# A change to a kernel

A Trainium2 kernel in Tile for eight cores. Each change is traced through the code before it is run; then its result is given, and at the end why.

## The inputs

From the reference program:

~~~python
D_MODEL = 2048
BATCH = 1
SEQ = 256
DEPTH = 2
D_MIX = D_MODEL
N_GROUPS = 4
GROUP_W = D_MIX // N_GROUPS
HEAD_DIM = 128
N_HEADS = GROUP_W // HEAD_DIM
DIFF_QK_DIM = HEAD_DIM // 2
MOBA_BLOCK = 256
MOBA_TOPK = 3
MOBA_Q_CHUNK = 64
GLA_DK = HEAD_DIM // 2
GLA_DV = HEAD_DIM
GLA_RANK = 16
GLA_TAU = 16.0
GLA_CHUNK = 64
Q_BLOCK = 128
ROPE_THETA = 500000.0
ROPE_FRACTION = 4
RMS_EPS = 1e-6
FOX_F_BIAS_CENTER = 3.0
SEGMENTS = (
    ("fox_q", GROUP_W), ("fox_k", GROUP_W), ("fox_v", GROUP_W),
    ("fox_f", N_HEADS), ("fox_g", GROUP_W),
    ("diff_q", GROUP_W), ("diff_k", GROUP_W), ("diff_v", GROUP_W), ("diff_g", GROUP_W),
    ("moba_q", GROUP_W), ("moba_k", GROUP_W), ("moba_v", GROUP_W), ("moba_g", GROUP_W),
    ("gla_q", N_HEADS * GLA_DK), ("gla_k", N_HEADS * GLA_DK), ("gla_v", N_HEADS * GLA_DV),
    ("gla_a", GLA_RANK), ("gla_g", GROUP_W),
)
D_IN = sum(w for _, w in SEGMENTS)
kernel_name = "hymba_fox_diff_moba_gla_block"
def setup_float32(seed: int = 0) -> dict:
    key = jax.random.key(0)
    ks = jax.random.split(key, 11)
    f32 = jnp.float32
    nrm = jax.random.normal
    x = nrm(ks[0], (BATCH, SEQ, D_MODEL), f32)
    norm_g = 1.0 + 0.02 * nrm(ks[1], (DEPTH, D_MODEL), f32)
    w_in = nrm(ks[2], (DEPTH, D_MODEL, D_IN), f32) * D_MODEL ** -0.5
    fox_fb = FOX_F_BIAS_CENTER + 0.1 * nrm(ks[3], (DEPTH, N_HEADS), f32)
    diff_lam = 0.1 * nrm(ks[4], (DEPTH, 4, DIFF_QK_DIM), f32)
    diff_norm_g = 1.0 + 0.02 * nrm(ks[5], (DEPTH, HEAD_DIM), f32)
    gla_wa2 = nrm(ks[6], (DEPTH, GLA_RANK, N_HEADS * GLA_DK), f32) * GLA_RANK ** -0.5
    gla_ba = 0.1 * nrm(ks[7], (DEPTH, N_HEADS * GLA_DK), f32)
    gla_norm_g = 1.0 + 0.02 * nrm(ks[8], (DEPTH, GLA_DV), f32)
    w_out = nrm(ks[9], (DEPTH, D_MIX, D_MODEL), f32) * D_MIX ** -0.5
    final_norm_g = 1.0 + 0.02 * nrm(ks[10], (D_MODEL,), f32)
    return {"x": x, "norm_g": norm_g, "w_in": w_in, "fox_fb": fox_fb, "diff_lam": diff_lam,
            "diff_norm_g": diff_norm_g, "gla_wa2": gla_wa2, "gla_ba": gla_ba,
            "gla_norm_g": gla_norm_g, "w_out": w_out, "final_norm_g": final_norm_g}
def setup_float32(seed=0):
    import zlib
    import numpy as np
    out = dict(_drawn_inputs(seed))
    spreads = {}
    factors = {'fox_fb': 54.248,
     'diff_norm_g': 8.0,
     'gla_ba': 3.264,
     'gla_norm_g': 7.087,
     'final_norm_g': 8.205}
    for name, (base, spread) in spreads.items():
        noise = np.random.default_rng([zlib.crc32(name.encode()), seed]).standard_normal(out[name].shape)
        drawn = base * np.exp(spread * noise) if base else spread * noise
        out[name] = jnp.asarray(drawn.astype(out[name].dtype))
    for name, factor in factors.items():
        out[name] = (out[name] * factor).astype(out[name].dtype)
    return out
def setup_inputs():
    return {k: jnp.asarray(v).astype(jnp.bfloat16) for k, v in setup_float32(0).items()}
~~~

## The kernel

This version passes the check below. Parts that the changes do not touch are left out, as marked.

~~~python
import math
import numpy as np
import concourse.bass as bass
from concourse import mybir
AF = mybir.ActivationFunctionType
OP = mybir.AluOpType
AX = mybir.AxisListType
BF = mybir.dt.bfloat16
F32 = mybir.dt.float32
D = 2048
SEQ = 256
EPS = 1e-6
NEG = -1e30
SIG_FLOOR = -44.0
DIFF, FOX, MOBA, GLA = range(4)
SLOT_ROWS = (2, 3, 0, 1, 4, 5, 6, 7)
def input_shard_spec():
    return {}
def _bf16(a):
    import ml_dtypes
    return np.ascontiguousarray(a).astype(ml_dtypes.bfloat16)
def _rope_tables(width, rot, groups):
# ... lines 23 to 29 left out
    for g in range(groups):
# ... lines 31 to 35 left out
        for i in range(half):
            r[o + half + i, o + i] = 1.0
            r[o + i, o + half + i] = 1.0
    return c, s, r
def kernel(tc, ins, outs):
    nc = tc.nc
# ... lines 42 to 48 left out
    mc, ms, mr = _rope_tables(128, 32, 1)
# ... lines 50 to 58 left out
    with tc.sbuf_pool(name="per", bufs=1) as per, tc.sbuf_pool(name="wk", bufs=1) as wk, \
            tc.sbuf_pool(name="wk2", bufs=2) as wk2, tc.psum_pool(name="pp", bufs=8) as pp, \
            tc.manual_schedule(engines={mybir.EngineType.PE, mybir.EngineType.Activation, mybir.EngineType.DVE, mybir.EngineType.SP}):
        def P(shape, dt, name):
            return per.tile(shape, dt, name=name, tag=name)
        def W(shape, dt, name):
            return wk.tile(shape, dt, name=name, tag=name)
        def W2(shape, dt, name):
            return wk2.tile(shape, dt, name=name, tag=name)
        def PS():
            return pp.tile([128, 512], F32, name="bank", tag="bank")
        def PSB():
            return pp.tile([128, 1024], BF, name="bank", tag="bank")
        warm = P([128, 512], BF, "warm")
        nc.vector.memset(warm[:], 0.0)
        ones_b = P([128, 128], BF, "ones_b")
# ... lines 75 to 77 left out
        epst = P([128, 1], F32, "epst")
# ... lines 79 to 82 left out
        ident = P([128, 128], BF, "ident")
# ... lines 84 to 104 left out
        nc.scalar.preload_act_table_set("natural_log_exp_and_others")
        def keep_warm(n, width=512):
            ps = PS()
            for _ in range(n):
                nc.tensor.matmul(ps[:, 0:width], lhsT=warm[:, 0:128], rhs=warm[:, 0:width], start=True, stop=True)
# ... lines 110 to 112 left out
        def load_w(l, seg, p):
            src, n = segs[seg]
            rows = w_in[l, :, :].rearrange("(two k p) c -> p k two c", p=128, two=2) if l == 0 else w_in[l, :, :].rearrange("(k two p) c -> p k two c", p=128, two=2)
            return nc.sync.dma_start(out=wt[l][seg, p][:], in_=rows[:, :, p, bass.ds(src, n)])
        def load_wo(l, p):
            return nc.sync.dma_start(out=wo[l][p][:], in_=w_out[l, :, :].rearrange("(k two p) c -> p k two c", p=128, two=2)[:, :, p, bass.ds(pid * 256, 256)])
# ... lines 119 to 139 left out
        par2 = P([8, 128], BF, "par2")
# ... lines 141 to 144 left out
        lamt = P([128, 2, 4, 64], BF, "lamt")
        nc.gpsimd.dma_start(out=lamt[:], in_=ins["diff_lam"][:, :, :].partition_broadcast(128))
        fbt = P([128, 2, 2], BF, "fbt")
# ... lines 148 to 180 left out
        def x_squares(hf):
            for i in range(2 * hf, 2 * hf + 2):
                nc.scalar.activation(junk[:, 0, :], xs[i][:, 0, :], AF.Square, accum_out=ssp[:, 0, i:i + 1])
                nc.vector.scalar_tensor_tensor(junk[:, 1, :], xs[i][:, 1, :], 1.0, xs[i][:, 1, :], OP.mult, OP.mult, accum_out=ssp[:, 1, i:i + 1])
            if hf == 1:
                nc.vector.tensor_reduce(ss0[:], ssp[:], AX.X, OP.add)
        x_half(0)
        x_squares(0)
        def rstd_of(dst, src, n):
            tmp = W2(list(dst.shape), F32, f"rs_ln{dst.shape[1]}")
            nc.scalar.activation(tmp[:], src, AF.Ln, bias=epst[0:dst.shape[0], :], scale=1.0 / n)
            nc.scalar.activation(dst, tmp[:], AF.Exp, scale=-0.5)
        rst = P([128, 2], F32, "rst")
        rbc = P([128, SEQ], F32, "rbc")
        csr = P([128, 2, SEQ], BF, "csr")
        dgr = P([128, 2, 128], F32, "rs_diag")
        def row_stats(ss):
            rstd_of(rst[:], ss, D)
            for a in range(2):
                nc.vector.tensor_scalar(dgr[:, a, :], ident_f[:], rst[:, a:a + 1], None, OP.mult)
        def row_bcast():
            ps = PS()
            nc.tensor.matmul(ps[:, 0:256], lhsT=ones_f[:, 0:128], rhs=dgr[:].rearrange("p a b -> p (a b)"), start=True, stop=True)
            return ps
        def rope_tab():
            nc.vector.tensor_tensor(csr[:], typt[:].rearrange("p (a b) -> p a b", a=2), rbc[:].unsqueeze(1).to_broadcast([128, 2, SEQ]), OP.mult)
        lam = P([128, 2], F32, "lam")
        lp = P([128, 2, 2, 64], F32, "lp")
        lsum = P([128, 4], F32, "lsum")
        fb = P([128, 2, 2], F32, "fb")
        parx = P([128, 8], F32, "parx")
        ng = P([128, 4], F32, "ng")
        def params():
            nc.vector.tensor_copy(fb[:], fbt[:])
            nc.vector.tensor_tensor(lp[:], lamt[:, :, 0::2, :], lamt[:, :, 1::2, :], OP.mult)
            nc.vector.tensor_reduce(lsum[:], lp[:].rearrange("p a b c -> p (a b) c"), AX.X, OP.add)
            nc.scalar.activation(lsum[:], lsum[:], AF.Exp)
            pst = PSB()
            nc.tensor.transpose(pst[:, 0:8], par2[:], ident[0:8, 0:8])
            nc.vector.tensor_copy(parx[:], pst[:, 0:8])
            for l in range(2):
                li = 0.8 - 0.6 * math.exp(-0.3 * l)
                nc.vector.tensor_tensor(lam[:, l:l + 1], lsum[:, 2 * l + 1:2 * l + 2], lsum[:, 2 * l:2 * l + 1], OP.subtract)
                nc.vector.tensor_scalar(lam[:, l:l + 1], lam[:, l:l + 1], -li, None, OP.add)
                nc.vector.tensor_scalar(ng[:, l:l + 1], parx[:, 2 + l:3 + l], 1.0 - li, None, OP.mult)
            nc.vector.tensor_copy(ng[:, 2:4], parx[:, 4:6])
        mix = [[P([128, SEQ], BF, f"mix{l}{h}") for h in range(2)] for l in range(2)]
        def layer(l, xt):
            w = wt[l]
            rb2 = rbc[:].unsqueeze(1).to_broadcast([128, 2, SEQ])
            v2 = lambda ap: ap.rearrange("p (a b) -> p a b", a=2)
            first = l == 0
            def proj(s, n=2, ps=None, ph=(0, 1)):
                ps = PS() if ps is None else ps
                for p in ph:
                    for h in range(n):
                        for i in range(8):
                            nc.tensor.matmul(ps[:, h * 256:(h + 1) * 256], lhsT=w[s, p][:, i, h * 128:(h + 1) * 128], rhs=xt(i, p),
                                             start=(p == 0 and i == 0 and h == 0), stop=(p == 1 and i == 7), skip_group_check=True)
                return ps
            def proj_h(s, h, ps=None, ph=(0, 1)):
                ps = PS() if ps is None else ps
                for p in ph:
                    for i in range(8):
                        nc.tensor.matmul(ps[:, 0:256], lhsT=w[s, p][:, i, h * 128:(h + 1) * 128], rhs=xt(i, p), start=(p == 0 and i == 0), stop=(p == 1 and i == 7))
                return ps
            pq_ = proj("q", ph=(0,))
            if first:
                x_half(1)
                x_squares(1)
            proj("q", ps=pq_, ph=(1,))
            row_stats((ss0 if first else ss1)[:])
            pk_ = proj("k", ph=(0,))
            rps = row_bcast()
            if first:
                params()
            proj("k", ps=pk_, ph=(1,))
            def proj_e(n):
                ps = PS()
                for p in range(2):
                    for a in range(2):
                        for i in range(8):
                            nc.tensor.matmul(ps[:, a * 16:a * 16 + n], lhsT=xt(i, p)[:, a * 128:(a + 1) * 128], rhs=w["e", p][:, i, 0:n],
                                             start=(p == 0 and i == 0 and a == 0), stop=(p == 1 and i == 7), skip_group_check=True)
                return ps
            def proj_v(a, ps=None, ph=(0, 1)):
                ps = PS() if ps is None else ps
                for p in ph:
                    for i in range(8):
                        nc.tensor.matmul(ps[:, 0:256], lhsT=xt(i, p)[:, a * 128:(a + 1) * 128], rhs=w["v", p][:, i, :], start=(p == 0 and i == 0), stop=(p == 1 and i == 7))
                return ps
            def evac_v(ps, a):
                va = W([128, 256], BF, f"vs{a}")
                nc.vector.tensor_scalar(va[:], ps[:, 0:256], rst[:, a:a + 1], None, OP.mult)
                return va
            def gate_g(ps, h):
                g = W([128, SEQ], BF, f"g{h}")
                nc.vector.tensor_tensor(g[:], ps[:, 0:256], rbc[:], OP.mult)
                gc = W([128, SEQ], BF, f"gc{h}")
                nc.vector.tensor_scalar(gc[:], g[:], SIG_FLOOR, None, OP.max)
                return g, gc
            def gate_s(gg, h):
                s = W([128, SEQ], F32, f"gs{h}")
                nc.scalar.activation(s[:], gg[1][:], AF.Exp, scale=-1.0)
                nc.scalar.activation(s[:], s[:], AF.Ln, bias=1.0)
                nc.scalar.activation(gg[1][:], s[:], AF.Exp, scale=-1.0)
            def gate_m(gg, h, ngc):
                gt = W([128, SEQ], BF, f"gate{h}")
                if ngc is not None:
                    nc.vector.scalar_tensor_tensor(gt[:], gg[0][:], ngc, gg[1][:], OP.mult, OP.mult)
                else:
                    nc.vector.tensor_tensor(gt[:], gg[0][:], gg[1][:], OP.mult)
                return gt
            def pv(vs, pt, h):
                o = PS()
                nc.tensor.matmul(o[:, 0:256], lhsT=vs[0][:, h * 128:(h + 1) * 128], rhs=pt[:, 0:256], start=True, stop=False)
                nc.tensor.matmul(o[:, 128:256], lhsT=vs[1][:, h * 128:(h + 1) * 128], rhs=pt[:, 256:384], start=False, stop=True)
                return o
            def mean_sq(o):
                sq = W2([128, SEQ], BF, "sq")
                nc.scalar.activation(sq[:], o[:, 0:256], AF.Square)
                m = PS()
                nc.tensor.matmul(m[:, 0:256], lhsT=ones_b[:], rhs=sq[:], start=True, stop=True)
                return m
            def inv_rms(m):
                r = W2([128, SEQ], BF, "rn")
                rstd_of(r[:], m[:, 0:256], 128)
                return r
            def rope_raw(ps, scale):
                raw = W2([128, 512], BF, "raw")
                nc.scalar.activation(raw[:], ps[:], AF.Copy, scale=scale)
                return raw
            def rope_apply(raw, name):
                pr = PS()
                nc.tensor.matmul(pr[:], lhsT=rot, rhs=raw[:], start=True, stop=True)
                t1 = W2([128, 2, SEQ], BF, "t1")
                t2 = W2([128, 2, SEQ], BF, "t2")
                nc.vector.tensor_tensor(t1[:], v2(raw[:]), csr[:, 0, :].unsqueeze(1).to_broadcast([128, 2, SEQ]), OP.mult)
                nc.vector.tensor_tensor(t2[:], v2(pr[:]), csr[:, 1, :].unsqueeze(1).to_broadcast([128, 2, SEQ]), OP.mult)
                q = W([128, 2, SEQ], BF, name)
                nc.vector.tensor_tensor(q[:], t1[:], t2[:], OP.add)
                return q
            def scores(pairs, bias):
                ss = [PS() for _ in pairs]
                for s in ss:
                    nc.tensor.matmul(s[:, 0:128], lhsT=ident[:], rhs=mask, start=True, stop=False, skip_group_check=True)
                    nc.tensor.matmul(s[:, 256:384], lhsT=ident[:], rhs=mask, start=False, stop=False, skip_group_check=True)
                for s, (qh, kh) in zip(ss, pairs):
                    nc.tensor.matmul(s[:, 0:128], lhsT=qh[:, 0:128], rhs=kh[:, 0:128], start=False, stop=bias is None, skip_group_check=True)
                    nc.tensor.matmul(s[:, 128:384], lhsT=qh[:, 128:256], rhs=kh[:, 0:256], start=False, stop=bias is None, skip_group_check=True)
                if bias is not None:
                    for i, s in enumerate(ss):
                        nc.tensor.matmul(s[:, 0:128], lhsT=bias[0][i], rhs=bias[1][:, 0:128], start=False, stop=True, skip_group_check=True)
                        nc.tensor.matmul(s[:, 128:384], lhsT=bias[0][i], rhs=bias[1], start=False, stop=True, skip_group_check=True)
                return ss
            def negmax(s, tag):
                nm = W([128, 2], F32, f"nm{tag}")
                nc.vector.tensor_reduce(nm[:, 0:1], s[:, 0:128], AX.X, OP.max, negate=True)
                nc.vector.tensor_reduce(nm[:, 1:2], s[:, 128:384], AX.X, OP.max, negate=True)
                return nm
            def expo(s, nm, tag):
                p = W([128, 384], BF, f"p{tag}")
                sm = W([128, 2], F32, f"sm{tag}")
                nc.scalar.activation(p[:, 0:128], s[:, 0:128], AF.Exp, bias=nm[:, 0:1], accum_out=sm[:, 0:1])
                nc.scalar.activation(p[:, 128:384], s[:, 128:384], AF.Exp, bias=nm[:, 1:2], accum_out=sm[:, 1:2])
                return p, sm
            def diag(sm, tag, neglam=None):
                rs = W([128, 2], F32, f"rs{tag}")
                nc.vector.reciprocal(rs[:], sm[:])
                dg = W([128, 2, 128], BF, f"dg{tag}")
                for a in range(2):
                    if neglam is None:
                        nc.vector.tensor_scalar(dg[:, a, :], ident[:], rs[:, a:a + 1], None, OP.mult)
                    else:
                        nc.vector.tensor_scalar(dg[:, a, :], ident[:], rs[:, a:a + 1], neglam, OP.mult, OP.mult)
                return dg
            def transposed(pairs, h):
                ps = PS()
                for blk, (lo, a) in enumerate(((0, 0), (128, 1), (256, 1))):
                    for i, (p, dg) in enumerate(pairs):
                        nc.tensor.matmul(ps[:, blk * 128:(blk + 1) * 128], lhsT=p[:, lo:lo + 128], rhs=dg[:, a, :], start=(i == 0), stop=(i == len(pairs) - 1))
                pt = W([128, 384], BF, f"pt{h}")
                nc.scalar.activation(pt[:], ps[:, 0:384], AF.Copy)
                return pt
            for arm in tc.Switch(typ, 4):
                nc.vector.tensor_copy(rbc[:], rps[:, 0:256])
                if arm == GLA:
                    aps_ = proj_e(16)
                    ab = W([128, 2, 16], BF, "ab")
                    for a in range(2):
                        nc.vector.tensor_scalar(ab[:, a, :], aps_[:, a * 16:(a + 1) * 16], rst[:, a:a + 1], None, OP.mult)
                    aps = PSB()
                    for a in range(2):
                        nc.tensor.transpose(aps[0:16, a * 128:(a + 1) * 128], ab[:, a, :], ident[:])
                    aT = W([16, SEQ], BF, "aT")
                    nc.vector.tensor_copy(aT[:], aps[0:16, 0:256])
                    lps = PS()
                    nc.tensor.matmul(lps[:, 0:256], lhsT=wa2[:, l, :], rhs=aT[:], start=True, stop=True)
                    z = W([128, SEQ], F32, "gz")
                    nc.vector.tensor_scalar(z[:], lps[:, 0:256], parx[:, 6 + l:7 + l], None, OP.add)
                    za = W([128, SEQ], F32, "gza")
                    nc.scalar.activation(za[:], z[:], AF.Abs)
                    nc.scalar.activation(za[:], za[:], AF.Exp, scale=-1.0)
                    nc.scalar.activation(za[:], za[:], AF.Ln, bias=1.0)
                    qs = W([128, SEQ], F32, "gq")
                    nc.vector.scalar_tensor_tensor(qs[:], pq_[:, 0:256], 64 ** -0.5, rbc[:], OP.mult, OP.mult)
                    ks = W([128, SEQ], F32, "gk")
                    nc.vector.tensor_tensor(ks[:], pk_[:, 0:256], rbc[:], OP.mult)
                    g0 = proj_h("g", 0)
                    ls = W([128, SEQ], F32, "gls")
                    nc.vector.scalar_tensor_tensor(ls[:], z[:], 0.0, za[:], OP.min, OP.subtract)
                    cu = W([128, SEQ], F32, "gcu")
                    nc.vector.tensor_tensor_scan(cu[:], ones_f[:], ls[:], 0.0, OP.mult, OP.add)
                    dq = W([128, SEQ], F32, "gdq")
                    dk = W([128, 768], F32, "gdk")
                    kt = W([128, 768], BF, "gkt")
                    offs = (0, 128, 256, 512)
                    for b in range(4):
                        n = 128 if b < 2 else 256
                        rf = cu[:, 64 * b + 31:64 * b + 32]
                        nc.vector.tensor_scalar(dq[:, 64 * b:64 * b + 64], cu[:, 64 * b:64 * b + 64], rf, 1280.0, OP.subtract, OP.min)
                        nc.vector.tensor_scalar(dk[:, offs[b]:offs[b] + n], cu[:, 0:n], rf, -1280.0, OP.subtract, OP.max)
                    nc.scalar.activation(dq[:], dq[:], AF.Exp, scale=1.0 / 16.0)
                    nc.scalar.activation(dk[:], dk[:], AF.Exp, scale=-1.0 / 16.0)
                    gg0 = gate_g(g0, 0)
                    qt = W([128, SEQ], BF, "gqt")
                    nc.vector.tensor_tensor(qt[:], qs[:], dq[:], OP.mult)
                    nc.vector.tensor_tensor(v2(kt[:, 0:256]), v2(dk[:, 0:256]), ks[:, 0:128].unsqueeze(1).to_broadcast([128, 2, 128]), OP.mult)
                    nc.vector.tensor_tensor(v2(kt[:, 256:768]), v2(dk[:, 256:768]), ks[:].unsqueeze(1).to_broadcast([128, 2, 256]), OP.mult)
                    gate_s(gg0, 0)
                    vp0 = proj_v(0)
                    vs = [evac_v(vp0, 0)]
                    vp1 = proj_v(1)
                    vs.append(evac_v(vp1, 1))
                    g1 = proj_h("g", 1, ph=(0,))
                    tri16 = typt[:, 0:128].bitcast(mybir.dt.int32)
                    pts, sps = [], []
                    for h in range(2):
                        r = slice(64 * h, 64 * h + 64)
                        s = PS()
                        for b in range(4):
                            nc.tensor.matmul(s[:, 64 * b:64 * b + 64], lhsT=kt[r, offs[b]:offs[b] + 128], rhs=qt[r, 64 * b:64 * b + 64], start=True, stop=True)
                            if b >= 2:
                                c0 = 256 + 64 * (b - 2)
                                nc.tensor.matmul(s[:, c0:c0 + 64], lhsT=kt[r, offs[b] + 128:offs[b] + 256], rhs=qt[r, 64 * b:64 * b + 64], start=True, stop=True)
                        sps.append(s)
                    proj_h("g", 1, g1, ph=(1,))
                    for h, s in enumerate(sps):
                        pt = W([128, 384], BF, f"pt{h}")
                        nc.gpsimd.memset(pt[:], 0.0)
                        nc.vector.copy_predicated(pt[:, 0:128], tri16, s[:, 0:128])
                        nc.scalar.activation(pt[:, 128:256], s[:, 128:256], AF.Copy)
                        nc.vector.copy_predicated(pt[:, 256:384], tri16, s[:, 256:384])
                        pts.append(pt)
                    ngc = ng[:, 2 + l:3 + l]
                    gt0 = gate_m(gg0, 0, ngc)
                    os_ = [pv(vs, pts[h], h) for h in range(2)]
                    ms = [mean_sq(o) for o in os_]
                    keep_warm(6)
                    gg1 = gate_g(g1, 1)
                    tmp0 = W([128, SEQ], BF, "onum0")
                    nc.vector.tensor_tensor(tmp0[:], os_[0][:, 0:256], gt0[:], OP.mult)
                    r0 = inv_rms(ms[0])
                    nc.vector.tensor_tensor(mix[l][0][:], tmp0[:], r0[:], OP.mult)
                    gate_s(gg1, 1)
                    r1 = inv_rms(ms[1])
                    tmp1 = W([128, SEQ], BF, "onum1")
                    nc.vector.tensor_tensor(tmp1[:], os_[1][:, 0:256], r1[:], OP.mult)
                    gt1 = gate_m(gg1, 1, ngc)
                    nc.vector.tensor_tensor(mix[l][1][:], tmp1[:], gt1[:], OP.mult)
                    continue
                bias = None
                if arm == FOX:
                    fps = proj_e(2)
                    q = W([128, 2, SEQ], BF, "qs")
                    nc.vector.scalar_tensor_tensor(q[:], v2(pq_[:]), 128 ** -0.5, rb2, OP.mult, OP.mult)
                    z = W([128, 2, 2], F32, "z")
                    for a in range(2):
                        nc.vector.scalar_tensor_tensor(z[:, a, :], fps[:, a * 16:a * 16 + 2], rst[:, a:a + 1], fb[:, l, :], OP.mult, OP.add)
                    k = W([128, 2, SEQ], BF, "ks")
                    nc.vector.tensor_tensor(k[:], v2(pk_[:]), rb2, OP.mult)
                    za = W([128, 2, 2], F32, "za")
                    nc.scalar.activation(za[:], z[:], AF.Abs)
                    nc.scalar.activation(za[:], za[:], AF.Exp, scale=-1.0)
                    nc.scalar.activation(za[:], za[:], AF.Ln, bias=1.0)
                    lf = W([128, 2, 2], F32, "lf")
                    nc.vector.scalar_tensor_tensor(lf[:], z[:], 0.0, za[:], OP.min, OP.subtract)
                    g0 = proj_h("g", 0)
                    cps = PS()
                    for a in range(2):
                        nc.tensor.matmul(cps[0:2, 0:256], lhsT=lf[:, a, :], rhs=typt[:, a * 256:(a + 1) * 256], start=(a == 0), stop=(a == 1))
                    cn = W([2, 256], F32, "cn")
                    nc.vector.tensor_scalar(cn[:], cps[0:2, 0:256], -1.0, None, OP.mult)
                    bias = ([selt[:, h, :] for h in range(2)], cn[:])
                    vp0 = proj_v(0, ph=(0,))
                else:
                    rope_tab()
                    rq = rope_raw(pq_, 64 ** -0.5 if arm == DIFF else 128 ** -0.5)
                    rk = rope_raw(pk_, 1.0)
                    g0 = proj_h("g", 0, ph=(0,))
                    q = rope_apply(rq, "qs")
                    k = rope_apply(rk, "ks")
                    proj_h("g", 0, g0, ph=(1,))
                    vp0 = proj_v(0, ph=(0,))
                gg0 = gate_g(g0, 0)
                gate_s(gg0, 0)
                if arm == DIFF:
                    prs = [(q[64 * j:64 * j + 64, h, :], k[64 * j:64 * j + 64, h, :]) for h in range(2) for j in range(2)]
                    tags = ("00", "01", "10", "11")
                else:
                    prs = [(q[:, h, :], k[:, h, :]) for h in range(2)]
                    tags = ("0", "1")
                sc = scores(prs, bias)
                proj_v(0, vp0, ph=(1,))
                nl = lam[:, l:l + 1]
                vs, pts = [], []
                nms = [negmax(s, t) for s, t in zip(sc, tags)]
                pr = [expo(s, m, t) for s, m, t in zip(sc, nms, tags)]
                vs.append(evac_v(vp0, 0))
                def dia(i):
                    return diag(pr[i][1], tags[i], nl if arm == DIFF and i % 2 else None)
                ngc = ng[:, l:l + 1] if arm == DIFF else None
                if arm == DIFF:
                    dgs = [dia(0), dia(1)]
                    vp1 = proj_v(1)
                    pts.append(transposed([(pr[0][0], dgs[0]), (pr[1][0], dgs[1])], 0))
                    dgs += [dia(2), dia(3)]
                    vs.append(evac_v(vp1, 1))
                    g1 = proj_h("g", 1, ph=(0,))
                    pts.append(transposed([(pr[2][0], dgs[2]), (pr[3][0], dgs[3])], 1))
                    os_ = [pv(vs, pts[0], 0)]
                    proj_h("g", 1, g1, ph=(1,))
                    os_.append(pv(vs, pts[1], 1))
                    ms = [mean_sq(o) for o in os_]
                    keep_warm(6)
                    gt0 = gate_m(gg0, 0, ngc)
                    tmp0 = W([128, SEQ], BF, "onum0")
                    nc.vector.tensor_tensor(tmp0[:], os_[0][:, 0:256], gt0[:], OP.mult)
                    r0 = inv_rms(ms[0])
                    gg1 = gate_g(g1, 1)
                    nc.vector.tensor_tensor(mix[l][0][:], tmp0[:], r0[:], OP.mult)
                    gate_s(gg1, 1)
                    r1 = inv_rms(ms[1])
                    gt1 = gate_m(gg1, 1, ngc)
                    tmp1 = W([128, SEQ], BF, "onum1")
                    nc.vector.tensor_tensor(tmp1[:], os_[1][:, 0:256], gt1[:], OP.mult)
                    nc.vector.tensor_tensor(mix[l][1][:], tmp1[:], r1[:], OP.mult)
                else:
                    dgs = [dia(0), dia(1)]
                    vp1 = proj_v(1)
                    vs.append(evac_v(vp1, 1))
                    gt0 = gate_m(gg0, 0, ngc)
                    g1 = proj_h("g", 1, ph=(0,))
                    for h in range(2):
                        pts.append(transposed([(pr[h][0], dgs[h])], h))
                    o0 = pv(vs, pts[0], 0)
                    nc.vector.tensor_tensor(mix[l][0][:], o0[:, 0:256], gt0[:], OP.mult)
                    proj_h("g", 1, g1, ph=(1,))
                    o1 = pv(vs, pts[1], 1)
                    keep_warm(6)
                    gg1 = gate_g(g1, 1)
                    gate_s(gg1, 1)
                    gt1 = gate_m(gg1, 1, None)
                    nc.vector.tensor_tensor(mix[l][1][:], o1[:, 0:256], gt1[:], OP.mult)
        groups = [list(range(8))]
        SYNC = mybir.DependencyInfo(mybir.DependencyClass.Sync, mybir.DependencyReason.DATA)
        def after(load, trig):
            tc.add_manual_dep(load.ins, trig.ins.name, SYNC, reason="weights behind the exchange")
        def gather_mix(l):
            ma = [per.tile([128, 8, SEQ], BF, name=f"mall{l}{h}", tag=f"mall{h}") for h in range(2)]
            with tc.collective(replica_groups=groups, shared_outs=[m[:] for m in ma], sems=2) as cc:
                for h in range(2):
                    inc = cc.remote_dma_broadcast_einops(ma[h][:], mix[l][h][:], remote_sem=cc.sems[h], repeat="R p f -> S p R f")
                trig = cc.last_trigger
                for h in range(2):
                    cc.wait_inc(cc.sems[h], inc, acquire=[ma[h][:]])
            return ma, trig
        layer(0, lambda i, p: xT[4 * p + i // 2][:, i % 2, :])
        ma, trig = gather_mix(0)
# ... lines 560 to 565 left out
        with tc.collective(replica_groups=groups, shared_outs=[xall[0][:], xall[1][:], ssall[:]], sems=3) as cc:
            pos = [PS() for m in range(2)]
            for m in range(2):
                for a in range(2):
# ... lines 570 to 598 left out
        ma, _ = gather_mix(1)
# ... lines 600 to 631 left out
~~~

## The check

Each version is built for the chip and then run in the instruction-level simulator with its race detector on. The run must end, and the outputs must be finite and agree with the reference within bounds. A version can fail by a data race, a semaphore race, a deadlock, NaN or inf, wrong values, a read of memory that it has not written, or a refusal by the build. The simulator fills memory that was never written with NaN and refuses most reads of bytes that still belong to an earlier tile. Tile gives a tile its slot at its first write; tiles of one tag take their slots in the order in which the code first writes them, while other ready work may be reordered; a deadlock over slots is found when the kernel is built.

## Change 1, to the kernel above

~~~diff
--- before.py
+++ after.py
@@ -12,6 +12,7 @@
 EPS = 1e-6
 NEG = -1e30
 SIG_FLOOR = -44.0
+LOGSIG_FLOOR = -80.0
 DIFF, FOX, MOBA, GLA = range(4)
 SLOT_ROWS = (2, 3, 0, 1, 4, 5, 6, 7)
 def input_shard_spec():
@@ -210,20 +211,21 @@
         fb = P([128, 2, 2], F32, "fb")
         parx = P([128, 8], F32, "parx")
         ng = P([128, 4], F32, "ng")
-        def params():
-            nc.vector.tensor_copy(fb[:], fbt[:])
-            nc.vector.tensor_tensor(lp[:], lamt[:, :, 0::2, :], lamt[:, :, 1::2, :], OP.mult)
-            nc.vector.tensor_reduce(lsum[:], lp[:].rearrange("p a b c -> p (a b) c"), AX.X, OP.add)
-            nc.scalar.activation(lsum[:], lsum[:], AF.Exp)
-            pst = PSB()
-            nc.tensor.transpose(pst[:, 0:8], par2[:], ident[0:8, 0:8])
-            nc.vector.tensor_copy(parx[:], pst[:, 0:8])
-            for l in range(2):
-                li = 0.8 - 0.6 * math.exp(-0.3 * l)
-                nc.vector.tensor_tensor(lam[:, l:l + 1], lsum[:, 2 * l + 1:2 * l + 2], lsum[:, 2 * l:2 * l + 1], OP.subtract)
-                nc.vector.tensor_scalar(lam[:, l:l + 1], lam[:, l:l + 1], -li, None, OP.add)
-                nc.vector.tensor_scalar(ng[:, l:l + 1], parx[:, 2 + l:3 + l], 1.0 - li, None, OP.mult)
-            nc.vector.tensor_copy(ng[:, 2:4], parx[:, 4:6])
+        def params(arm, ps):
+            nc.vector.tensor_copy(parx[:], ps[:, 256:264])
+            if arm == FOX:
+                nc.vector.tensor_copy(fb[:], fbt[:])
+            if arm == GLA:
+                nc.vector.tensor_copy(ng[:, 2:4], parx[:, 4:6])
+            if arm == DIFF:
+                nc.vector.tensor_tensor(lp[:], lamt[:, :, 0::2, :], lamt[:, :, 1::2, :], OP.mult)
+                nc.vector.tensor_reduce(lsum[:], lp[:].rearrange("p a b c -> p (a b) c"), AX.X, OP.add)
+                nc.scalar.activation(lsum[:], lsum[:], AF.Exp)
+                for l in range(2):
+                    li = 0.8 - 0.6 * math.exp(-0.3 * l)
+                    nc.vector.tensor_tensor(lam[:, l:l + 1], lsum[:, 2 * l + 1:2 * l + 2], lsum[:, 2 * l:2 * l + 1], OP.subtract)
+                    nc.vector.tensor_scalar(lam[:, l:l + 1], lam[:, l:l + 1], -li, None, OP.add)
+                    nc.vector.tensor_scalar(ng[:, l:l + 1], parx[:, 2 + l:3 + l], 1.0 - li, None, OP.mult)
         mix = [[P([128, SEQ], BF, f"mix{l}{h}") for h in range(2)] for l in range(2)]
         def layer(l, xt):
             w = wt[l]
@@ -253,7 +255,7 @@
             pk_ = proj("k", ph=(0,))
             rps = row_bcast()
             if first:
-                params()
+                nc.tensor.matmul(rps[:, 256:264], lhsT=par2[:], rhs=ident[0:8, 0:8], start=False, stop=True, skip_group_check=True)
             proj("k", ps=pk_, ph=(1,))
             def proj_e(n):
                 ps = PS()
@@ -269,6 +271,17 @@
                     for i in range(8):
                         nc.tensor.matmul(ps[:, 0:256], lhsT=xt(i, p)[:, a * 128:(a + 1) * 128], rhs=w["v", p][:, i, :], start=(p == 0 and i == 0), stop=(p == 1 and i == 7))
                 return ps
+            def steps(s, h, ps):
+                for p in range(2):
+                    for i in range(8):
+                        if s == "v":
+                            nc.tensor.matmul(ps[:, 0:256], lhsT=xt(i, p)[:, h * 128:(h + 1) * 128], rhs=w["v", p][:, i, :], start=(p == 0 and i == 0), stop=(p == 1 and i == 7))
+                        else:
+                            nc.tensor.matmul(ps[:, 0:256], lhsT=w[s, p][:, i, h * 128:(h + 1) * 128], rhs=xt(i, p), start=(p == 0 and i == 0), stop=(p == 1 and i == 7))
+                        yield
+            def go(it, n=16):
+                for _, _ in zip(range(n), it):
+                    pass
             def evac_v(ps, a):
                 va = W([128, 256], BF, f"vs{a}")
                 nc.vector.tensor_scalar(va[:], ps[:, 0:256], rst[:, a:a + 1], None, OP.mult)
@@ -306,6 +319,36 @@
                 r = W2([128, SEQ], BF, "rn")
                 rstd_of(r[:], m[:, 0:256], 128)
                 return r
+            def tail_normed(vs, pts, gt0, g1, sg1, ngc, n):
+                o0 = pv(vs, pts[0], 0)
+                sq0, sq1 = (W2([128, SEQ], BF, "sq") for _ in range(2))
+                nc.scalar.activation(sq0[:], o0[:, 0:256], AF.Square)
+                go(sg1, n)
+                o1 = pv(vs, pts[1], 1)
+                nc.scalar.activation(sq1[:], o1[:, 0:256], AF.Square)
+                m0, m1 = PS(), PS()
+                nc.tensor.matmul(m0[:, 0:256], lhsT=ones_b[:], rhs=sq0[:], start=True, stop=True)
+                go(sg1)
+                nc.tensor.matmul(m1[:, 0:256], lhsT=ones_b[:], rhs=sq1[:], start=True, stop=True)
+                keep_warm(6)
+                t0, t1 = (W2([128, SEQ], F32, "rs_ln256") for _ in range(2))
+                r0, r1 = (W2([128, SEQ], BF, "rn") for _ in range(2))
+                s1 = W([128, SEQ], F32, "gs1")
+                tmp0 = W([128, SEQ], BF, "onum0")
+                nc.vector.tensor_tensor(tmp0[:], o0[:, 0:256], gt0[:], OP.mult)
+                nc.scalar.activation(t0[:], m0[:, 0:256], AF.Ln, bias=epst[:], scale=1.0 / 128)
+                g, gc = gate_g(g1, 1)
+                nc.scalar.activation(r0[:], t0[:], AF.Exp, scale=-0.5)
+                nc.scalar.activation(t1[:], m1[:, 0:256], AF.Ln, bias=epst[:], scale=1.0 / 128)
+                nc.scalar.activation(s1[:], gc[:], AF.Exp, scale=-1.0)
+                nc.scalar.activation(r1[:], t1[:], AF.Exp, scale=-0.5)
+                nc.scalar.activation(s1[:], s1[:], AF.Ln, bias=1.0)
+                nc.vector.tensor_tensor(mix[l][0][:], tmp0[:], r0[:], OP.mult)
+                tmp1 = W([128, SEQ], BF, "onum1")
+                nc.vector.scalar_tensor_tensor(tmp1[:], o1[:, 0:256], ngc, g[:], OP.mult, OP.mult)
+                nc.scalar.activation(gc[:], s1[:], AF.Exp, scale=-1.0)
+                nc.vector.tensor_tensor(tmp1[:], tmp1[:], r1[:], OP.mult)
+                nc.vector.tensor_tensor(mix[l][1][:], tmp1[:], gc[:], OP.mult)
             def rope_raw(ps, scale):
                 raw = W2([128, 512], BF, "raw")
                 nc.scalar.activation(raw[:], ps[:], AF.Copy, scale=scale)
@@ -363,56 +406,69 @@
                 nc.scalar.activation(pt[:], ps[:, 0:384], AF.Copy)
                 return pt
             for arm in tc.Switch(typ, 4):
+                if first and arm == DIFF:
+                    params(arm, rps)
                 nc.vector.tensor_copy(rbc[:], rps[:, 0:256])
+                if first and arm != DIFF:
+                    params(arm, rps)
                 if arm == GLA:
+                    keep_warm(2)
                     aps_ = proj_e(16)
+                    qs = W([128, SEQ], F32, "gq")
+                    nc.vector.scalar_tensor_tensor(qs[:], pq_[:, 0:256], 64 ** -0.5, rbc[:], OP.mult, OP.mult)
                     ab = W([128, 2, 16], BF, "ab")
                     for a in range(2):
                         nc.vector.tensor_scalar(ab[:, a, :], aps_[:, a * 16:(a + 1) * 16], rst[:, a:a + 1], None, OP.mult)
+                    g0 = PS()
+                    sg0 = steps("g", 0, g0)
+                    go(sg0, 5)
                     aps = PSB()
                     for a in range(2):
                         nc.tensor.transpose(aps[0:16, a * 128:(a + 1) * 128], ab[:, a, :], ident[:])
                     aT = W([16, SEQ], BF, "aT")
                     nc.vector.tensor_copy(aT[:], aps[0:16, 0:256])
+                    ks = W([128, SEQ], F32, "gk")
+                    nc.vector.tensor_tensor(ks[:], pk_[:, 0:256], rbc[:], OP.mult)
+                    go(sg0, 4)
                     lps = PS()
                     nc.tensor.matmul(lps[:, 0:256], lhsT=wa2[:, l, :], rhs=aT[:], start=True, stop=True)
+                    go(sg0)
+                    vp0 = PS()
+                    go(steps("v", 0, vp0))
+                    zc = W([128, SEQ], F32, "gza")
+                    nc.vector.tensor_scalar(zc[:], lps[:, 0:256], parx[:, 6 + l:7 + l], LOGSIG_FLOOR, OP.add, OP.max)
                     z = W([128, SEQ], F32, "gz")
                     nc.vector.tensor_scalar(z[:], lps[:, 0:256], parx[:, 6 + l:7 + l], None, OP.add)
-                    za = W([128, SEQ], F32, "gza")
-                    nc.scalar.activation(za[:], z[:], AF.Abs)
-                    nc.scalar.activation(za[:], za[:], AF.Exp, scale=-1.0)
-                    nc.scalar.activation(za[:], za[:], AF.Ln, bias=1.0)
-                    qs = W([128, SEQ], F32, "gq")
-                    nc.vector.scalar_tensor_tensor(qs[:], pq_[:, 0:256], 64 ** -0.5, rbc[:], OP.mult, OP.mult)
-                    ks = W([128, SEQ], F32, "gk")
-                    nc.vector.tensor_tensor(ks[:], pk_[:, 0:256], rbc[:], OP.mult)
-                    g0 = proj_h("g", 0)
+                    nc.scalar.activation(zc[:], zc[:], AF.Exp, scale=-1.0)
+                    nc.scalar.activation(zc[:], zc[:], AF.Ln, bias=1.0)
                     ls = W([128, SEQ], F32, "gls")
-                    nc.vector.scalar_tensor_tensor(ls[:], z[:], 0.0, za[:], OP.min, OP.subtract)
+                    nc.vector.scalar_tensor_tensor(ls[:], zc[:], -1.0, z[:], OP.mult, OP.min)
                     cu = W([128, SEQ], F32, "gcu")
                     nc.vector.tensor_tensor_scan(cu[:], ones_f[:], ls[:], 0.0, OP.mult, OP.add)
                     dq = W([128, SEQ], F32, "gdq")
                     dk = W([128, 768], F32, "gdk")
                     kt = W([128, 768], BF, "gkt")
                     offs = (0, 128, 256, 512)
+                    refs = [cu[:, 64 * b + 31:64 * b + 32] for b in range(4)]
+                    def key_shift(b):
+                        n = 128 if b < 2 else 256
+                        nc.vector.tensor_scalar(dk[:, offs[b]:offs[b] + n], cu[:, 0:n], refs[b], -1280.0, OP.subtract, OP.max)
                     for b in range(4):
-                        n = 128 if b < 2 else 256
-                        rf = cu[:, 64 * b + 31:64 * b + 32]
-                        nc.vector.tensor_scalar(dq[:, 64 * b:64 * b + 64], cu[:, 64 * b:64 * b + 64], rf, 1280.0, OP.subtract, OP.min)
-                        nc.vector.tensor_scalar(dk[:, offs[b]:offs[b] + n], cu[:, 0:n], rf, -1280.0, OP.subtract, OP.max)
+                        nc.vector.tensor_scalar(dq[:, 64 * b:64 * b + 64], cu[:, 64 * b:64 * b + 64], refs[b], 1280.0, OP.subtract, OP.min)
                     nc.scalar.activation(dq[:], dq[:], AF.Exp, scale=1.0 / 16.0)
-                    nc.scalar.activation(dk[:], dk[:], AF.Exp, scale=-1.0 / 16.0)
-                    gg0 = gate_g(g0, 0)
+                    key_shift(0)
+                    key_shift(1)
+                    nc.scalar.activation(dk[:, 0:256], dk[:, 0:256], AF.Exp, scale=-1.0 / 16.0)
+                    key_shift(2)
+                    key_shift(3)
+                    nc.scalar.activation(dk[:, 256:768], dk[:, 256:768], AF.Exp, scale=-1.0 / 16.0)
                     qt = W([128, SEQ], BF, "gqt")
                     nc.vector.tensor_tensor(qt[:], qs[:], dq[:], OP.mult)
                     nc.vector.tensor_tensor(v2(kt[:, 0:256]), v2(dk[:, 0:256]), ks[:, 0:128].unsqueeze(1).to_broadcast([128, 2, 128]), OP.mult)
                     nc.vector.tensor_tensor(v2(kt[:, 256:768]), v2(dk[:, 256:768]), ks[:].unsqueeze(1).to_broadcast([128, 2, 256]), OP.mult)
+                    gg0 = gate_g(g0, 0)
                     gate_s(gg0, 0)
-                    vp0 = proj_v(0)
                     vs = [evac_v(vp0, 0)]
-                    vp1 = proj_v(1)
-                    vs.append(evac_v(vp1, 1))
-                    g1 = proj_h("g", 1, ph=(0,))
                     tri16 = typt[:, 0:128].bitcast(mybir.dt.int32)
                     pts, sps = [], []
                     for h in range(2):
@@ -424,7 +480,8 @@
                                 c0 = 256 + 64 * (b - 2)
                                 nc.tensor.matmul(s[:, c0:c0 + 64], lhsT=kt[r, offs[b] + 128:offs[b] + 256], rhs=qt[r, 64 * b:64 * b + 64], start=True, stop=True)
                         sps.append(s)
-                    proj_h("g", 1, g1, ph=(1,))
+                    vp1 = PS()
+                    go(steps("v", 1, vp1))
                     for h, s in enumerate(sps):
                         pt = W([128, 384], BF, f"pt{h}")
                         nc.gpsimd.memset(pt[:], 0.0)
@@ -434,38 +491,30 @@
                         pts.append(pt)
                     ngc = ng[:, 2 + l:3 + l]
                     gt0 = gate_m(gg0, 0, ngc)
-                    os_ = [pv(vs, pts[h], h) for h in range(2)]
-                    ms = [mean_sq(o) for o in os_]
-                    keep_warm(6)
-                    gg1 = gate_g(g1, 1)
-                    tmp0 = W([128, SEQ], BF, "onum0")
-                    nc.vector.tensor_tensor(tmp0[:], os_[0][:, 0:256], gt0[:], OP.mult)
-                    r0 = inv_rms(ms[0])
-                    nc.vector.tensor_tensor(mix[l][0][:], tmp0[:], r0[:], OP.mult)
-                    gate_s(gg1, 1)
-                    r1 = inv_rms(ms[1])
-                    tmp1 = W([128, SEQ], BF, "onum1")
-                    nc.vector.tensor_tensor(tmp1[:], os_[1][:, 0:256], r1[:], OP.mult)
-                    gt1 = gate_m(gg1, 1, ngc)
-                    nc.vector.tensor_tensor(mix[l][1][:], tmp1[:], gt1[:], OP.mult)
+                    vs.append(evac_v(vp1, 1))
+                    g1 = PS()
+                    sg1 = steps("g", 1, g1)
+                    go(sg1, 5)
+                    tail_normed(vs, pts, gt0, g1, sg1, ngc, 4)
                     continue
                 bias = None
                 if arm == FOX:
+                    g0 = proj_h("g", 0, ph=(0,))
                     fps = proj_e(2)
                     q = W([128, 2, SEQ], BF, "qs")
                     nc.vector.scalar_tensor_tensor(q[:], v2(pq_[:]), 128 ** -0.5, rb2, OP.mult, OP.mult)
                     z = W([128, 2, 2], F32, "z")
                     for a in range(2):
                         nc.vector.scalar_tensor_tensor(z[:, a, :], fps[:, a * 16:a * 16 + 2], rst[:, a:a + 1], fb[:, l, :], OP.mult, OP.add)
+                    za = W([128, 2, 2], F32, "za")
+                    nc.vector.tensor_scalar(za[:], z[:], LOGSIG_FLOOR, None, OP.max)
                     k = W([128, 2, SEQ], BF, "ks")
                     nc.vector.tensor_tensor(k[:], v2(pk_[:]), rb2, OP.mult)
-                    za = W([128, 2, 2], F32, "za")
-                    nc.scalar.activation(za[:], z[:], AF.Abs)
                     nc.scalar.activation(za[:], za[:], AF.Exp, scale=-1.0)
                     nc.scalar.activation(za[:], za[:], AF.Ln, bias=1.0)
                     lf = W([128, 2, 2], F32, "lf")
-                    nc.vector.scalar_tensor_tensor(lf[:], z[:], 0.0, za[:], OP.min, OP.subtract)
-                    g0 = proj_h("g", 0)
+                    nc.vector.scalar_tensor_tensor(lf[:], za[:], -1.0, z[:], OP.mult, OP.min)
+                    proj_h("g", 0, g0, ph=(1,))
                     cps = PS()
                     for a in range(2):
                         nc.tensor.matmul(cps[0:2, 0:256], lhsT=lf[:, a, :], rhs=typt[:, a * 256:(a + 1) * 256], start=(a == 0), stop=(a == 1))
@@ -506,25 +555,12 @@
                     pts.append(transposed([(pr[0][0], dgs[0]), (pr[1][0], dgs[1])], 0))
                     dgs += [dia(2), dia(3)]
                     vs.append(evac_v(vp1, 1))
-                    g1 = proj_h("g", 1, ph=(0,))
+                    gt0 = gate_m(gg0, 0, ngc)
+                    g1 = PS()
+                    sg1 = steps("g", 1, g1)
+                    go(sg1, 7)
                     pts.append(transposed([(pr[2][0], dgs[2]), (pr[3][0], dgs[3])], 1))
-                    os_ = [pv(vs, pts[0], 0)]
-                    proj_h("g", 1, g1, ph=(1,))
-                    os_.append(pv(vs, pts[1], 1))
-                    ms = [mean_sq(o) for o in os_]
-                    keep_warm(6)
-                    gt0 = gate_m(gg0, 0, ngc)
-                    tmp0 = W([128, SEQ], BF, "onum0")
-                    nc.vector.tensor_tensor(tmp0[:], os_[0][:, 0:256], gt0[:], OP.mult)
-                    r0 = inv_rms(ms[0])
-                    gg1 = gate_g(g1, 1)
-                    nc.vector.tensor_tensor(mix[l][0][:], tmp0[:], r0[:], OP.mult)
-                    gate_s(gg1, 1)
-                    r1 = inv_rms(ms[1])
-                    gt1 = gate_m(gg1, 1, ngc)
-                    tmp1 = W([128, SEQ], BF, "onum1")
-                    nc.vector.tensor_tensor(tmp1[:], os_[1][:, 0:256], gt1[:], OP.mult)
-                    nc.vector.tensor_tensor(mix[l][1][:], tmp1[:], r1[:], OP.mult)
+                    tail_normed(vs, pts, gt0, g1, sg1, ngc, 4)
                 else:
                     dgs = [dia(0), dia(1)]
                     vp1 = proj_v(1)
@@ -540,8 +576,9 @@
                     keep_warm(6)
                     gg1 = gate_g(g1, 1)
                     gate_s(gg1, 1)
-                    gt1 = gate_m(gg1, 1, None)
-                    nc.vector.tensor_tensor(mix[l][1][:], o1[:, 0:256], gt1[:], OP.mult)
+                    og1 = W([128, SEQ], BF, "og1")
+                    nc.vector.tensor_tensor(og1[:], o1[:, 0:256], gg1[0][:], OP.mult)
+                    nc.vector.tensor_tensor(mix[l][1][:], og1[:], gg1[1][:], OP.mult)
         groups = [list(range(8))]
         SYNC = mybir.DependencyInfo(mybir.DependencyClass.Sync, mybir.DependencyReason.DATA)
         def after(load, trig):
~~~

### Trace

1. The hunks in order.
 - `LOGSIG_FLOOR = -80.0` is a new constant.
 - `params(arm, ps)` now runs inside the switch, reads `ps[:, 256:264]`, and fills `fb`, `ng`, `lam` per arm.
 - The PSB transpose becomes a matmul into `rps[:, 256:264]`.
 - `steps`/`go` issue a projection in pieces.
 - `tail_normed` uses tags sq, rs_ln256, rn, gs1, onum0, onum1, g1, gc1.
 - The GLA arm is reordered: `zc` under tag gza, `dk` exponentiated in two parts, `keep_warm(2)` added.
 - FOX splits g0 and changes its log-sigmoid.
 - DIFF moves `gt0` and calls the tail.
 - MOBA and FOX replace tag gate1 by og1.

2. Does the parameter matmul add onto stale PSUM? `row_bcast` issues `ps[:, 0:256] ... start=True`, then `rps[:, 256:264] ... start=False` follows on PE. The Trainium skill's PSUM page says a first matmul clears the bits of the whole 2 KiB bank on the quadrants it writes, and a later one without the flag overwrites where the bit is clear. Output columns 0 to 255 set their own bits only; 256 to 263 stay clear in all four quadrants, so the eight columns are overwritten. Matmuls start and complete in program order.

3. Shapes there: `lhsT=par2[:]` is [8,128], `rhs=ident[0:8, 0:8]` is [8,8], both bf16, so the output is [128,8] fp32. That is par2 transposed, one bank, legal for PE. The values are the old transpose's. par2's load lies in left-out lines, but the old transpose read the same bytes at nearly the same place.

4. Who writes the parameters before each read? In layer 0 every arm copies `parx`. FOX then writes `fb`, read in `z`. GLA writes `ng[:, 2:4]`, read as `ng[:, 2 + l:3 + l]`; `parx[:, 6 + l:7 + l]` is read after its copy. DIFF writes `lam[:, 0:2]` and `ng[:, 0:2]`, read through `nl` and `ngc`. MOBA slices `lam` into `nl`, but `dia` passes it only for DIFF. Layer 1 skips both calls.

5. Could layer 1 enter an arm whose parameters layer 0 never wrote? Both layers switch on the same `typ`, so a core takes the same arm twice, and both columns (l = 0, 1) were filled in layer 0, in DIFF by the loop `for l in range(2)`. Writers and readers of fb, lam, ng, parx are DVE instructions on persistent tiles, whose dependencies are tracked. In layer 1 `rps[:, 256:264]` is neither written nor read. This closes.

6. Does DIFF's early `params` form a wait cycle? DVE does the `lp` product and reduce, ACT does Exp on `lsum`, DVE subtracts, then copies `rbc`. ACT's earlier work does not need `rbc`; `rope_raw` comes after in its order. No cycle.

7. Does `go` lose a matmul? `zip(range(n), it)` advances range first, so exhaustion does not pull from the generator. g0 in GLA: 5 + 4 + 7 = 16. g1 in GLA: 5 + 4 + 7. g1 in DIFF: 7 + 4 + 5. For `go(steps("v", 0, vp0))` the 16th next issues the matmul with p=1, i=7, stop=True before yielding. First trip p=0, i=0 has start=True; middle p=1, i=0 has start=False. Each accumulator has its own bank, so matmuls interleaved into other banks leave its bits alone.

8. PSUM slots in GLA by first write, leaving out the four tiles of `x_half(1)` in layer 0: 1 pq, 2 pk, 3 rps, 4 warm, 5 aps_, 6 g0, 7 aps, 8 lps, 9 vp0, 10 and 11 scores, 12 vp1, 13 g1, 14 o0, 15 o1, 16 m0, 17 m1, 18 warm. Does a late tile wait on a reader that needs PE later? Tile 9 needs pq, read by `qs`, which needs only `rbc`. Tile 10 needs pk, read by `ks`, behind aT, whose transposes precede. Tile 14 needs g0, read by `gate_g` ahead of the evacuation of vp0. Tiles 17 and 18 need vp0 and the first scores, both already read for the o products. No backward dependence.

9. Would holding pq, pk, rps through the whole arm, leaving five banks, break it? At the score stage g0, vp0, two scores and vp1 make five; in the tail g1, o0, o1, m0, m1 make five, and the last `keep_warm` waits only on DVE and ACT readers that need no later PE work. It still drains.

10. DIFF: g0, two rotations, vp0, four scores are tiles 4 to 11; vp1 12, transpose 13, g1 14, transpose 15, o0 16, o1 17, m0 18, m1 19, warm 20. vp1 needs g0, released by `gate_g` earlier in DVE order; o0 needs a score consumed by `expo`; tile 20 needs vp1, evacuated. FOX: g0, fps, cps, vp0 are 4 to 7, scores 8 and 9; 9 needs pq, read by `q`. Both clear.

11. The tail's engine order. ACT: Square o0, Square o1, Ln t0, Exp r0, Ln t1, Exp s1, Exp r1, Ln s1, Exp gc. DVE: tmp0, g, gc, mix0, tmp1, tmp1 times r1, mix1. Exp s1 waits for gc, which waits only for g1's finished group and tmp0. mix0 waits for r0, earlier on ACT. The two sq, rs_ln256 and rn tiles fit `bufs=2`. ACT overwrites gc only after reading it into s1. No cycle; each DVE instruction has at most one PSUM tensor input.

12. Values: `ls = min(-ln(1+exp(-max(z,-80))), z)`. The bound e^80 is about 5.5e34, finite in fp32. Is Ln sound that far out, given `SIG_FLOOR = -44.0`? The Trainium skill does not say. GLA's z is a roughly unit-scale product plus bias near 0.33 in spread; FOX's bias is near 163, giving exp about 0, Ln(1) = 0 and lf = 0, equal to the old form. Neither approaches -44, so the question is not exercised.

13. Algebra of the tail: mix1 = o1·ngc·g·r1·sigmoid, the old product reordered with bf16 roundings; og1 likewise. `dk` parts [0:256] and [256:768] are both shifted before their own Exp. og1 adds 512 bytes and tag gate1, no longer used, frees 512.

14. Weighing: no place led to a failure. The riskiest access is the start=False write to `rps[:, 256:264]`, closed by `row_bcast`'s start=True just before it on PE; next is layer 1 reading arm-written parameters, closed by the shared `typ`. Code left out after the exchange could hold another reader, but the lines shown forecast a pass.

Verdict before the run: it passes the check (chance of passing: 83 in 100).

### Result

The version passed the check.

## Why change 1 passed

A near version deadlocked:

~~~text
concourse.bass_interp.DeadlockException: Deadlock detected!
Tile bank_447 (needed by I-454, InstMatmult from kernel.py::373) is waiting for a slot of tag 'bank' (without tag= or offset=, a tile's tag is its name) of pool 'pp' (bufs=8); all of that tag's slots are held by bank_269, bank_340, bank_357, bank_359, bank_427, bank_444, bank_445, bank_446.
If the tiles on a line above must be live at the same time, raise bufs= for their tag or give some of them another tag.
Core 0, ins I-455, InstMatmult from kernel.py::374 deadlocked waiting for instruction I-454, InstMatmult from kernel.py::373 to start in instruction I-455
[cut]
~~~

From that version to this one (the hunks that bear on the fault; 4 others are left out):

~~~diff
--- before.py
+++ after.py
@@ -212,10 +212,6 @@
         parx = P([128, 8], F32, "parx")
         ng = P([128, 4], F32, "ng")
-        def params_t():
-            pst = PSB()
-            nc.tensor.transpose(pst[:, 0:8], par2[:], ident[0:8, 0:8])
-            return pst
-        def params(arm, pst):
-            nc.vector.tensor_copy(parx[:], pst[:, 0:8])
+        def params(arm, ps):
+            nc.vector.tensor_copy(parx[:], ps[:, 256:264])
             if arm == FOX:
                 nc.vector.tensor_copy(fb[:], fbt[:])
@@ -260,5 +256,5 @@
             rps = row_bcast()
             if first:
-                ppt = params_t()
+                nc.tensor.matmul(rps[:, 256:264], lhsT=par2[:], rhs=ident[0:8, 0:8], start=False, stop=True, skip_group_check=True)
             proj("k", ps=pk_, ph=(1,))
             def proj_e(n):
@@ -412,8 +408,8 @@
             for arm in tc.Switch(typ, 4):
                 if first and arm == DIFF:
-                    params(arm, ppt)
+                    params(arm, rps)
                 nc.vector.tensor_copy(rbc[:], rps[:, 0:256])
                 if first and arm != DIFF:
-                    params(arm, ppt)
+                    params(arm, rps)
                 if arm == GLA:
                     keep_warm(2)
~~~

The tightest place is the DIFF arm's four score banks. `pq_`, `pk_` and `rps` are first written before `tc.Switch` and read inside the arms. The near version had a fourth such tile, `pst` from `params_t`.

In that run bank_447 was refused. I-454 and I-455 sit on consecutive lines, which fit the two mask matmuls of `scores`, and bank_444 to bank_447 would then be DIFF's four score tiles. The message names no variables, but its numbers fit one common count of tiles and instructions. The sixteen matmuls of `proj("k", ph=(0,))` fit between 340 and 357, and the one of `row_bcast` between 357 and 359. The eight matmuls of `vp0`'s first half with the eight tiles and instructions of `gate_g` and `gate_s` fit between 427 and 444, and the mask matmuls of three score tiles between 447 and I-454. By that count bank_340 is `pk_`, bank_357 `rps`, bank_359 `pst` and bank_427 `vp0`, which leaves `pq_` for bank_269.

The rule, read from the message, is that a bank allocated before the switch is not given back within an arm, even though its readers there come before `scores`. Four outer banks plus `vp0` and three scores fill `bufs=8`, and `vp0` cannot be released before its second half, which PE issues after the scores.

This version writes the parameters into `rps[:, 256:264]`, so three outer banks remain. Three plus `vp0` plus four scores is exactly eight. The kernel before the change read `pst` ahead of the switch, so it freed that bank there. The write itself is safe: `row_bcast` clears the bank's bits with `start=True`, and the eight columns are then overwritten, by the Trainium skill's PSUM page.

On a chip. No chip run of this version is shown, and a pass in the simulator leaves that open.

The trace in hindsight. The forecast was right, but the bank count that decides the case was made for the wrong arm. Step 9 asked about `pq_`, `pk_` and `rps` held through the arm, and counted GLA's score stage and the shared tail only; DIFF's `scores`, which needs five, was not counted.

Step 8, "Tile 9 needs pq, read by `qs`", is false: the near run indicates that outer banks stay held in the arm. Step 10 repeats it for FOX with "9 needs pq, read by `q`". Its "vp1 needs g0" is false as well: with five banks in the arm, `vp0` and four scores hold all of them, so `vp1` waits for one of those. Step 8's "Tile 10 needs pk", "Tile 14 needs g0" and "Tiles 17 and 18 need vp0 and the first scores", and step 10's "tile 20 needs vp1", are wrong for the same reason: they rotate eight slots where only five rotate within an arm.

Steps 2 and 3 on the accumulate write hold. The result settles step 12's range doubt for these inputs in the simulator only.

To carry over. When a change leaves a PSUM tile written before a `tc.Switch` to be read inside its arms, count that bank as held through the arm, and recount the widest arm's simultaneous banks against `bufs`.
